# A change to a kernel

A Trainium2 kernel in raw Bass. Each change is traced through the code before it is run; then its result is given, and at the end why.

## The inputs

From the reference program:

~~~python
D_MODEL = 1024
BATCH = 1
SEQ = 512
DEPTH = 1
EPS = 1e-6
D_FF = 2816
MLA_HEADS = 8
QK_NOPE = 64
QK_ROPE = 32
V_DIM = 64
Q_LORA = 384
KV_LORA = 256
ROPE_THETA = 10000.0
DIL_PATTERNS = ((128, 1), (512, 4), (2048, 16))
DIL_GROUPS = len(DIL_PATTERNS)
DIL_HEADS_PER_GROUP = 8
DIL_HEADS = DIL_GROUPS * DIL_HEADS_PER_GROUP
DIL_HEAD_DIM = 64
MAX_DIL = max(r for _, r in DIL_PATTERNS)
NUM_BUCKETS = 32
MAX_DISTANCE = 2048
BLK = 128
MLA_WIDTH = MLA_HEADS * V_DIM
DIL_WIDTH = DIL_HEADS_PER_GROUP * DIL_HEAD_DIM
IN_SIZES = (Q_LORA, KV_LORA, QK_ROPE,
            DIL_HEADS * DIL_HEAD_DIM, DIL_HEADS * DIL_HEAD_DIM, DIL_HEADS * DIL_HEAD_DIM,
            D_MODEL, D_MODEL)
D_IN = int(sum(IN_SIZES))
IN_OFFSETS = tuple(int(v) for v in np.cumsum(IN_SIZES)[:-1])
NEG_INF = -1e30
kernel_name = "hybrid_mla_dilated_gated_macaron"
_drawn_inputs = setup_inputs
def setup_inputs(seed: int = 0) -> dict:
    key = jax.random.key(seed)
    ks = jax.random.split(key, 24)
    def w(k, shape, fan_in):
        return jax.random.normal(k, shape, jnp.float32) * (fan_in ** -0.5)
    def gain(k, shape):
        return 1.0 + 0.02 * jax.random.normal(k, shape, jnp.float32)
    x = jax.random.normal(ks[0], (BATCH, SEQ, D_MODEL), jnp.float32)
    offset = jax.random.randint(ks[1], (BATCH, 1), 0, 4096, dtype=jnp.int32)
    positions = offset + jnp.arange(SEQ, dtype=jnp.int32)[None, :]
    L = DEPTH
    return {
        "x": x,
        "positions": positions,
        "rel_bias": 0.5 * jax.random.normal(ks[2], (NUM_BUCKETS, DIL_HEADS), jnp.float32),
        "norm_final": gain(ks[3], (D_MODEL,)),
        "ffn1_norm": gain(ks[4], (L, D_MODEL)),
        "ffn1_w_gate": w(ks[5], (L, D_MODEL, D_FF), D_MODEL),
        "ffn1_w_up": w(ks[6], (L, D_MODEL, D_FF), D_MODEL),
        "ffn1_w_down": w(ks[7], (L, D_FF, D_MODEL), D_FF),
        "mix_norm": gain(ks[8], (L, D_MODEL)),
        "w_in": w(ks[9], (L, D_MODEL, D_IN), D_MODEL),
        "b_gate": 0.01 * jax.random.normal(ks[10], (L, 2 * D_MODEL), jnp.float32),
        "q_norm": gain(ks[11], (L, Q_LORA)),
        "w_uq": w(ks[12], (L, Q_LORA, MLA_HEADS * (QK_NOPE + QK_ROPE)), Q_LORA),
        "kv_norm": gain(ks[13], (L, KV_LORA)),
        "w_ukv": w(ks[14], (L, KV_LORA, MLA_HEADS * (QK_NOPE + V_DIM)), KV_LORA),
        "w_br_mla": w(ks[15], (L, MLA_WIDTH, D_MODEL), MLA_WIDTH),
        "w_br_dil": w(ks[16], (L, DIL_WIDTH, D_MODEL), DIL_WIDTH),
        "w_out": w(ks[17], (L, D_MODEL, D_MODEL), D_MODEL),
        "ffn2_norm": gain(ks[18], (L, D_MODEL)),
        "ffn2_w_gate": w(ks[19], (L, D_MODEL, D_FF), D_MODEL),
        "ffn2_w_up": w(ks[20], (L, D_MODEL, D_FF), D_MODEL),
        "ffn2_w_down": w(ks[21], (L, D_FF, D_MODEL), D_FF),
    }
def setup_inputs(seed=0):
    import zlib
    import numpy as np
    out = dict(_drawn_inputs(seed))
    spreads = {}
    factors = {'norm_final': 8.997,
     'ffn1_norm': 6.653,
     'mix_norm': 8.0,
     'b_gate': 64.0,
     'q_norm': 8.0,
     'kv_norm': 8.0,
     'ffn2_norm': 20.25}
    for name, (base, spread) in spreads.items():
        noise = np.random.default_rng([zlib.crc32(name.encode()), seed]).standard_normal(out[name].shape)
        drawn = base * np.exp(spread * noise) if base else spread * noise
        out[name] = __import__('jax').numpy.asarray(drawn.astype(out[name].dtype))
    for name, factor in factors.items():
        out[name] = (out[name] * factor).astype(out[name].dtype)
    return out
~~~

## The kernel

This version passes the check below. Parts that the changes do not touch are left out, as marked.

~~~python
import math
from contextlib import ExitStack
import concourse.bass as bass
import numpy as np
from concourse import mybir
F32 = mybir.dt.float32
F32R = mybir.dt.float32r
I32 = mybir.dt.int32
ALU = mybir.AluOpType
ACT = mybir.ActivationFunctionType
AX = mybir.AxisListType
P = 128
SEQ = 512
BLOCKS = SEQ // P
# ... lines 15 to 19 left out
MLA_HEADS, QK_NOPE, QK_ROPE, V_DIM = 8, 64, 32, 64
# ... lines 21 to 24 left out
GROUPS, GROUP_HEADS, HEAD_DIM = 3, 8, 64
PAIRS = GROUP_HEADS // 2
DIL_QKV = GROUPS * GROUP_HEADS * HEAD_DIM
# ... lines 28 to 52 left out
UP_BANKS = 4
# ... lines 54 to 56 left out
PIECES = {}
CHUNKS = {}
def _lay_out_stream():
    n = c = 0
    for name, pieces, chunks in (
        ("up1", 2 * KF, 2 * KF), ("down1", 3 * KM, KM), ("latent", 6, 6), ("mla", 2 * MLA_HEADS, 3 * MLA_HEADS),
        ("dil", 12 * PAIRS, 11 * PAIRS), ("merge", KM, 2 * KM), ("out", KM, KM),
        ("up2", 2 * KF, 2 * KF), ("down2", 3 * KM, KM),
    ):
        PIECES[name], CHUNKS[name] = n, c
        n, c = n + pieces, c + chunks
    PIECES["end"], CHUNKS["end"] = n, c
_lay_out_stream()
def first_chunk(h):
    return CHUNKS["mla"] + 3 * h
def gate_chunk(h):
    return CHUNKS["mla"] + 3 * h + 5
LATENTS = (KQ, KQ + 1, 0, 1, 2, None)
C_IDENT, C_ONES, C_EXPAND, C_FOLD = 0, P, 2 * P, 2 * P + SEQ
C_MOD = C_FOLD + SEQ
C_DIV = C_MOD + BLOCKS
C_CAUSAL = C_DIV + BLOCKS
C_FREQ = C_CAUSAL + P
C_TURN, C_PHASE, C_SIGN, C_EPS = C_FREQ + 1, C_FREQ + 2, C_FREQ + 3, C_FREQ + 4
C_END = C_FREQ + 5
G_FFN1, G_MIX, G_FFN2, G_FINAL, G_Q, G_KV = 0, KM, 2 * KM, 3 * KM, 4 * KM, 4 * KM + KQ
G_BIAS = G_KV + KKV
G_END = G_BIAS + 2 * KM
# ... lines 85 to 90 stand in the diff
    scaled = np.log(d / np.float32(exact)) / np.float32(math.log(MAX_DISTANCE / exact))
    large = exact + (scaled * np.float32(NUM_BUCKETS - exact)).astype(np.int32)
    return np.where(distance < exact, distance, np.minimum(large, NUM_BUCKETS - 1))
def shape_constants():
    c = np.zeros((P, C_END), np.float32)
    p = np.arange(P)
    j = np.arange(SEQ)
    c[:, C_IDENT:C_IDENT + P] = np.eye(P)
    c[:, C_ONES:C_ONES + P] = 1.0
    c[:, C_EXPAND:C_EXPAND + SEQ] = p[:, None] == j[None, :] // 4
    c[:, C_MOD:C_MOD + BLOCKS] = p[:, None] % 4 == np.arange(4)
    c[:, C_FOLD:C_FOLD + SEQ] = p[:, None] == (4 * (j % P) + j // P)[None, :] % P
    c[:, C_DIV:C_DIV + BLOCKS] = p[:, None] // 32 == np.arange(4)
    c[:, C_CAUSAL:C_CAUSAL + P] = np.where(p[None, :] <= p[:, None], 0.0, NEG_INF)
    freq = 1.0 / ROPE_THETA ** (np.arange(0, QK_ROPE, 2, dtype=np.float32) / np.float32(QK_ROPE))
    for row in range(QK_NOPE, P):
        c[row, C_FREQ] = freq.astype(np.float32)[row % 16]
        cosine = row < QK_DIM
        c[row, C_TURN] = 0.25 if cosine else 0.0
        c[row, C_PHASE] = math.pi / 2 if cosine else 0.0
        c[row, C_SIGN] = -1.0 if QK_DIM <= row < QK_DIM + 16 else 1.0
    c[:, C_EPS] = EPS
    onehot = np.zeros((NUM_BUCKETS, T5_END), np.float32)
    mask = np.full((GROUP_HEADS, T5_END), NEG_INF, np.float32)
    for g, stride in enumerate(STRIDES):
# ... lines 116 to 119 left out
        at = T5_AT[g] + np.arange(T5_LEN[g])
# ... lines 121 to 123 left out
def decoder_layer(nc, x_t, positions, rel_bias, gains_in, tables, onehot_in, mask_in, ffn, w_latent, w_lora_up,
                  w_mla_gates, w_dil, w_branches, w_out, skew, y_t):
# ... lines 126 to 136 left out
    def sem(name):
        return ctx.enter_context(nc.semaphore(name))
    with ctx:
# ... lines 140 to 157 left out
        stats = sb("stats", [P, 2, GROUPS, 2, 2 * BLOCKS])
        exchanged = work[:, 3, 0:6 * 4 * 2 * BLOCKS]
        weight = sb("weight", [P, GROUPS, 4 * BLOCKS])
# ... lines 161 to 169 left out
        t5_onehot = shared("t5_onehot", [NUM_BUCKETS, T5_END])
        t5_mask = shared("t5_mask", [GROUP_HEADS, T5_END])
        t5_row = shared("t5_row", [GROUP_HEADS, T5_END])
        t5_rel = shared("t5_rel", [NUM_BUCKETS, GROUPS * GROUP_HEADS])
        give_back(7)
        mixed = shared("mixed", [P, 2 * PAIRS, SEQ])
# ... lines 176 to 191 left out
        give_back(14)
        bias0 = shared("bias0", [P, GROUP_HEADS, 2 * P])
        bias12 = shared("bias12", [P, 2, GROUP_HEADS, P])
        dil_q = shared("dil_q", [P, GROUPS, SEQ])
        dil_k = shared("dil_k", [P, GROUPS, SEQ])
        dil_vt = shared("dil_vt", [P, 2, SEQ])
        dil_v = shared("dil_v", [P, GROUPS, BLOCKS, P])
        dil_p = shared("dil_p", [P, 2, 15 * P])
        give_back(7)
        merged_hi = shared("merged_hi", [P, KM, SEQ], F32R)
        merged_lo = shared("merged_lo", [P, KM, SEQ], F32R)
        give_back(2)
        give_back(3)
        bank = [ctx.enter_context(nc.psum_tensor(f"bank{i}", [P, SEQ], F32)) for i in range(8)]
        raw_loaded = [sem(f"raw_loaded{i}") for i in range(RAW)]
        hi_ready, lo_ready = sem("hi_ready"), sem("lo_ready")
        piece_done = sem("piece_done")
        inner_done, chunk_taken = sem("inner_done"), sem("chunk_taken")
        x_loaded = [sem(f"x_loaded{k}") for k in range(KM)]
        gains_loaded, scalars_loaded = sem("gains_loaded"), sem("scalars_loaded")
        zeros_ready, position_loaded = sem("zeros_ready"), sem("position_loaded")
        const_loaded, table_loaded = sem("const_loaded"), sem("table_loaded")
        act_rounded, act_split = sem("act_rounded"), sem("act_split")
        squared, sumsq_added = sem("squared"), sem("sumsq_added")
        norm_full, root_ready, rstd_ready = sem("norm_full"), sem("root_ready"), sem("rstd_ready")
        silu_ready, hid_rounded, hid_split = sem("silu_ready"), sem("hid_rounded"), sem("hid_split")
        angle_ready, rows_ready = sem("angle_ready"), sem("rows_ready")
        setup_act, setup_pe = sem("setup_act"), sem("setup_pe")
        skew_stored, bias_loaded = sem("skew_stored"), sem("bias_loaded")
        own = sem("own")
        gate_ready = sem("gate_ready")
        head_ready, mask_ready = sem("head_ready"), sem("mask_ready")
        mla_scores, mla_max, mla_exp, mla_scaled = sem("mla_scores"), sem("mla_max"), sem("mla_exp"), sem("mla_scaled")
        turned, turned_taken, pv_done = sem("turned"), sem("turned_taken"), sem("pv_done")
        mixed_taken = sem("mixed_taken")
        dil_scores, dil_taken = sem("dil_scores"), sem("dil_taken")
        dil_max, dil_exp, dil_scaled = sem("dil_max"), sem("dil_exp"), sem("dil_scaled")
        v_turned, v_taken = sem("v_turned"), sem("v_taken")
        stats_moved, weight_ready, weight_exp = sem("stats_moved"), sem("weight_ready"), sem("weight_exp")
        mixed_rounded, mixed_split = sem("mixed_rounded"), sem("mixed_split")
        merge_ready, merged_rounded, merged_split = sem("merge_ready"), sem("merged_rounded"), sem("merged_split")
        y_ready, stored = sem("y_ready"), sem("stored")
        def load(sp, s, d, source, tiles):
            if s >= RAW:
                sp.wait_ge(lo_ready, s + d - (RAW - 1))
            sp.dma_start(raw[:, s % RAW, 0:tiles * P], source).then_inc(raw_loaded[s % RAW], 16)
        def split_hi(act, s, d, tiles):
            act.wait_ge(raw_loaded[s % RAW], 16 * (s // RAW + 1) + 16 // RAW * d)
            if s >= SPLIT:
                act.wait_ge(piece_done, s + d - (SPLIT - 1))
            nc.scalar.activation(w_hi[:, s % SPLIT, 0:tiles * P], raw[:, s % RAW, 0:tiles * P],
                                 ACT.Copy).then_inc(hi_ready, 1)
        def split_lo(dve, s, d, tiles):
            dve.wait_ge(hi_ready, s + d + 1)
            nc.vector.tensor_tensor(w_lo[:, s % SPLIT, 0:tiles * P], raw[:, s % RAW, 0:tiles * P],
                                    w_hi[:, s % SPLIT, 0:tiles * P].bitcast(F32),
                                    ALU.subtract).then_inc(lo_ready, 1)
        def multiply(s, tiles, out, hi, lo, start=True, stop=True, before=None):
            last = None
            for k, t in enumerate(tiles):
# ... lines 252 to 255 left out
                first, end = start and k == 0, stop and k == len(tiles) - 1
                nc.tensor.matmul(out, a, hi(k), start=first, stop=False)
# ... lines 258 to 264 left out
        def _(sp):
            def load_up_turn(f, turn, i):
                for q in range(4):
                    if f == 0 and turn == 0 and q == 0:
                        continue
                    source = ffn[f][q % 2][bass.ds(2 * (turn + i) + q // 2, 1)]
                    load(sp, PIECES[f"up{f + 1}"] + 4 * turn + q, 4 * i, source.rearrange("a p n -> p (a n)"), TILES)
            def load_down(f):
                with sp.Fori(0, KM // 4) as i:
                    for m in range(4):
                        row = ffn[f][2][bass.ds(4 * i + m, 1)].rearrange("a p n -> p (a n)")
                        for part, (a, b) in enumerate(DOWN_PARTS):
                            load(sp, PIECES[f"down{f + 1}"] + 3 * m + part, 12 * i, row[:, a * P:b * P], b - a)
# ... lines 278 to 287 left out
            for q in range(6):
                load(sp, PIECES["latent"] + q, 0, w_latent[q], TILES)
            s = PIECES["mla"]
            load(sp, s, 0, w_lora_up[0], LORA_TILES)
            load(sp, s + 1, 0, w_mla_gates[0], TILES)
            with sp.Fori(0, PAIRS - 1) as i:
                for h in range(2):
                    up, gate = (w[bass.ds(2 * i + h + 1, 1)].rearrange("a p n -> p (a n)") for w in (w_lora_up, w_mla_gates))
                    load(sp, s + 2 + 2 * h, 4 * i, up, LORA_TILES)
                    load(sp, s + 3 + 2 * h, 4 * i, gate, TILES)
            load(sp, s + 2 * MLA_HEADS - 2, 0, w_lora_up[MLA_HEADS - 1], LORA_TILES)
            load(sp, s + 2 * MLA_HEADS - 1, 0, w_mla_gates[MLA_HEADS - 1], TILES)
            with sp.Fori(0, PAIRS) as i:
                for q in range(10):
                    load(sp, PIECES["dil"] + q, 12 * i, w_dil[bass.ds(i, 1), q].rearrange("a p n -> p (a n)"), TILES)
                last_gate = w_dil[bass.ds(i, 1), 10].rearrange("a p n -> p (a n)")
                for part in range(2):
                    load(sp, PIECES["dil"] + 10 + part, 12 * i, last_gate[:, part * HALF * P:(part + 1) * HALF * P], HALF)
            for phase, source in (("merge", w_branches), ("out", w_out)):
                with sp.Fori(0, KM // 4) as i:
                    for q in range(4):
                        load(sp, PIECES[phase] + q, 4 * i, source[bass.ds(4 * i + q, 1)].rearrange("a p n -> p (a n)"), TILES)
            load_ffn(1)
            for k in range(KM):
                sp.wait_ge(y_ready, k + 1)
                sp.dma_start(y_t[k], x[:, k, :]).then_inc(stored, 16)
            sp.wait_ge(stored, 16 * KM)
        @block.gpsimd
        def _(pool):
            pool.dma_start(position_i[QK_NOPE:P, :], positions.to_broadcast([P - QK_NOPE, SEQ])).then_inc(position_loaded, 16)
            pool.dma_start(const[:, 0:C_FREQ], tables[:, 0:C_FREQ]).then_inc(const_loaded, 16)
            pool.dma_start(t5_onehot[:, :], onehot_in).then_inc(table_loaded, 16)
# ... lines 320 to 335 stand in the diff
                pe.wait_ge(const_loaded, 16)
                pe.wait_ge(sumsq_added, k)
                nc.tensor.matmul(out, ones, source, start=True, stop=True).then_inc(norm_full, 1)
            def up_turn(f, turn, i, first=False):
                for q in range(4):
                    s = PIECES[f"up{f + 1}"] + 4 * turn + q
                    c = CHUNKS[f"up{f + 1}"] + 4 * turn + q
                    if c >= UP_BANKS:
                        free_chunk(pe, c + 4 * i, UP_BANKS)
                    pe.wait_ge(lo_ready, s + 4 * i + 1)
                    def before(k):
                        if q == 0:
                            pe.wait_ge(act_split, (0, 2 * KM + KQ + KKV)[f] + k + 1)
                        if f == 0 and q == 2 and k == 4:
                            norm(KM, sumsq[:, :], bank[7][:, :])
                    multiply(s, range(TILES), bank[c % UP_BANKS][:, :], lambda k: act_hi[:, k, :],
                             lambda k: act_lo[:, k, :], before=before if first else None).then_inc(piece_done, 1)
                    if first and f and q == 0:
                        norm(3 * KM + KQ + KKV, sumsq[:, :], bank[7][:, :])
                    if first and f == 0 and q == 2:
                        pe.wait_ge(table_loaded, 48)
                        for g in range(GROUPS):
                            last = nc.tensor.matmul(bank[4 + g][0:GROUP_HEADS, 0:T5_LEN[g]],
                                                    t5_rel[:, g * GROUP_HEADS:(g + 1) * GROUP_HEADS],
                                                    t5_onehot[:, T5_AT[g]:T5_AT[g] + T5_LEN[g]], start=True, stop=True)
                        last.then_inc(setup_pe, 1)
            def down_turn(f, turn, i):
                for m in range(4):
                    c = CHUNKS[f"down{f + 1}"] + 4 * turn + m
                    free_chunk(pe, c + 4 * i)
                    for part, (a, b) in enumerate(DOWN_PARTS):
                        s = PIECES[f"down{f + 1}"] + 12 * turn + 3 * m + part
                        pe.wait_ge(lo_ready, s + 12 * i + 1)
                        pe.wait_ge(hid_split, KF * f + b)
                        multiply(s, range(b - a), bank[c % 2][:, :], lambda k: hid_hi[:, a + k, :],
                                 lambda k: hid_lo[:, a + k, :], start=part == 0, stop=part == 2).then_inc(piece_done, 1)
            def ffn_products(f):
                up_turn(f, 0, 0, first=True)
# ... lines 374 to 377 left out
            def project(s, d, c, bank_of, before=None):
                free_chunk(pe, c)
                pe.wait_ge(lo_ready, s + d + 1)
                multiply(s, range(TILES), bank_of, lambda k: act_hi[:, k, :], lambda k: act_lo[:, k, :],
                         before=before).then_inc(piece_done, 1)
# ... lines 383 to 386 left out
            for q in range(6):
# ... lines 388 to 394 left out
                pe.wait_ge(lo_ready, PIECES["latent"] + q + 1)
                multiply(PIECES["latent"] + q, range(TILES), bank[c % UP_BANKS][:, :], lambda k: act_hi[:, k, :],
                         lambda k: act_lo[:, k, :], before=before).then_inc(piece_done, 1)
# ... lines 398 to 400 left out
            def lora(s, d, h, i):
                pe.wait_ge(lo_ready, s + d + 1)
                c = first_chunk(h)
                for part, tiles in enumerate((range(KQ, LORA_TILES), range(KQ))):
                    free_chunk(pe, c + part + 6 * i)
                    base = tiles[0]
                    multiply(s, tiles, bank[(c + part) % 2][:, :], lambda k: lat_hi[:, base + k, :],
                             lambda k: lat_lo[:, base + k, :]).then_inc(piece_done if part else inner_done, 1)
# ... lines 409 to 425 left out
            def turn_probs(h, i, part):
# ... lines 427 to 430 left out
                for key in ((0,), (1,), (2, 3))[part]:
                    for b in range(key, BLOCKS):
                        row = b * (b + 1) // 2 + key
                        last = nc.tensor.transpose(bank[5 + unit % 2][:, at:at + P], mla_p[:, row * P:(row + 1) * P], ident)
                        at += P
                last.then_inc(turned, 1)
            def attend(h, i, part):
                unit = 4 * h + 1 + part
                pe.wait_ge(turned_taken, unit + 8 * i + 1)
                row = V_DIM * (h % 2)
                at = 0
                for key in ((0,), (1,), (2, 3))[part]:
                    width = SEQ - key * P
                    last = nc.tensor.matmul(bank[7][row:row + V_DIM, key * P:SEQ], mla_v[:, key, :],
                                            probs_t[:, (3 * h + part) % 2, at:at + width],
                                            start=key == 0, stop=key == 3, skip_group_check=True)
                    at += width
                last.then_inc(pv_done, 1)
            def attention(h, i, s, d):
# ... lines 450 to 455 left out
                if h < MLA_HEADS - 1:
# ... lines 457 to 459 left out
                else:
                    c = CHUNKS["dil"]
                    project(PIECES["dil"], 0, c, bank[c % 2][:, :], turn_early)
# ... lines 463 to 465 left out
            s = PIECES["mla"]
# ... lines 467 to 470 left out
            with pe.Fori(0, PAIRS - 1) as i:
                attention(0, i, s + 2, 4 * i)
                attention(1, i, s + 4, 4 * i)
            attention(MLA_HEADS - 2, 0, s + 2 * MLA_HEADS - 2, 0)
            attention(MLA_HEADS - 1, 0, None, 0)
            def tokens(g, b):
                return slice(b * P, (b + 1) * P) if g == 0 else slice(b, SEQ, BLOCKS)
            def dil_score(g, i):
                for e in range(2):
# ... lines 480 to 482 left out
                    rows = slice(HEAD_DIM * e, HEAD_DIM * (e + 1))
                    one, two = (bank[2], bank[3]) if e == 0 else (bank[4], bank[7])
                    for b in range(BLOCKS):
                        if g == 0:
                            out = (one[:, 0:P], one[:, P:3 * P], two[:, 0:2 * P], two[:, 2 * P:SEQ])[b]
                            keys = slice(max(b - 1, 0) * P, (b + 1) * P)
                        else:
                            out, keys = one[:, b * P:(b + 1) * P], tokens(g, b)
                        last = nc.tensor.matmul(out, dil_q[rows, g, tokens(g, b)], dil_k[rows, g, keys],
# ... lines 492 to 499 left out
            def turn_dil(e, part, i):
                unit = 4 * e + part
                pe.wait_ge(turned_taken, 4 * MLA_HEADS + unit + 8 * i - 1)
# ... lines 503 to 511 left out
            def attend_dil(e, part, i):
                unit = 4 * e + part
                pe.wait_ge(turned_taken, 4 * MLA_HEADS + unit + 8 * i + 1)
                rows = slice(HEAD_DIM * e, HEAD_DIM * (e + 1))
                pt = probs_t[:, unit % 2, :]
                if part < 2:
                    for n in range(2):
                        key = 2 * part + n
                        width = min(2 * P, SEQ - key * P)
                        last = nc.tensor.matmul(bank[2][rows, key * P:key * P + width], dil_v[:, 0, key, rows],
                                                pt[:, 2 * n * P:2 * n * P + width], start=key == 0, stop=False,
                                                skip_group_check=True)
                else:
                    for b in range(BLOCKS):
                        last = nc.tensor.matmul(bank[2][rows, b:SEQ:BLOCKS], dil_v[:, part - 1, b, rows],
# ... lines 527 to 529 left out
            def dilated_pair(i, first=False):
                s, d, c, e = PIECES["dil"], 12 * i, CHUNKS["dil"], 11 * i
                def dil_project(q):
                    free_chunk(pe, c + e + (q or -1))
                    pe.wait_ge(lo_ready, s + d + q + 1)
                    multiply(s + q, range(TILES), bank[(c + q) % 2][:, :], lambda k: act_hi[:, k, :],
                             lambda k: act_lo[:, k, :]).then_inc(piece_done, 1)
# ... lines 537 to 540 left out
                def last_gate(part):
                    pe.wait_ge(lo_ready, s + d + 10 + part + 1)
                    base = part * HALF
                    multiply(s + 10 + part, range(HALF), bank[4][:, :], lambda k: act_hi[:, base + k, :],
                             lambda k: act_lo[:, base + k, :], start=part == 0, stop=part == 1,
                             before=lambda k: use(base + k - 1) if k else None).then_inc(piece_done, 1)
                if not first:
# ... lines 548 to 550 left out
                pe.wait_ge(mixed_taken, PAIRS + i)
# ... lines 552 to 585 left out
            dilated_pair(0, first=True)
            with pe.Fori(1, PAIRS) as i:
                dilated_pair(i)
            with pe.Fori(0, KM // 4) as i:
                for q in range(4):
                    s, c = PIECES["merge"] + q, CHUNKS["merge"] + 2 * q
                    pe.wait_ge(lo_ready, s + 4 * i + 1)
                    for branch in range(2):
                        base = branch * PAIRS
                        free_chunk(pe, c + branch + 8 * i)
                        last = multiply(s, range(base, base + PAIRS), bank[branch][:, :], lambda k: act_hi[:, base + k, :],
                                        lambda k: act_lo[:, base + k, :],
                                        before=(lambda k: pe.wait_ge(mixed_split, base + k + 1)) if q == 0 else None)
                        last.then_inc(piece_done if branch else inner_done, 1)
            with pe.Fori(0, KM // 4) as i:
                for q in range(4):
                    s, c = PIECES["out"] + q, CHUNKS["out"] + q
                    free_chunk(pe, c + 4 * i)
                    pe.wait_ge(lo_ready, s + 4 * i + 1)
                    multiply(s, range(TILES), bank[c % 2][:, :], lambda k: merged_hi[:, k, :], lambda k: merged_lo[:, k, :],
                             before=(lambda k: pe.wait_ge(merged_split, k + 1)) if q == 0 else None).then_inc(piece_done, 1)
# ... lines 607 to 612 left out
        def _(act):
            act.dma_start(gains[:, :], gains_in).then_inc(gains_loaded, 16)
            act.dma_start(const[:, C_FREQ:C_END], tables[:, C_FREQ:C_END]).then_inc(scalars_loaded, 16)
            def round_scaled(source, gain, hi):
                act.wait_ge(gains_loaded, 16)
                nc.scalar.activation(hi, source, ACT.Copy, scale=gain).then_inc(act_rounded, 1)
            def round_chunk(k, source, gain, hi):
                if hi is not None:
                    round_scaled(source, gain, hi)
# ... lines 622 to 624 left out
                nc.scalar.activation(square[:, :], source, ACT.Square).then_inc(squared, 1)
# ... lines 626 to 635 left out
            def up_turn(f, turn, i, first=False):
                for q in range(4):
                    s = PIECES[f"up{f + 1}"] + 4 * turn + q
                    c = CHUNKS[f"up{f + 1}"] + 4 * turn + q
                    if first:
# ... lines 641 to 648 left out
                    else:
                        nc.scalar.activation(hid_hi[:, bass.ds(2 * i + j, 1), :],
                                             work[:, 3:4, :], ACT.Copy).then_inc(hid_rounded, 1)
            def down_turn(f, turn, i, gain, final):
                for m in range(4):
                    for part in range(3):
                        s = PIECES[f"down{f + 1}"] + 12 * turn + 3 * m + part
# ... lines 656 to 660 left out
                    chunk = bass.ds(4 * i + k, 1)
# ... lines 662 to 666 left out
                    else:
                        round_chunk(4 * i + k + before, x[:, chunk, :], gains[:, bass.ds(4 * i + k + gain, 1)],
# ... lines 669 to 682 left out
            up_turn(0, 0, 0, first=True)
# ... lines 684 to 690 left out
            for q in range(6):
                s = PIECES["latent"] + q
# ... lines 693 to 712 left out
            def gate_tanh(c, k):
                act.wait_ge(chunk_taken, c + 1)
                act.wait_ge(setup_act, 1)
                nc.scalar.activation(gates[:, bass.ds(k, 1), :], work[:, 0:1, :], ACT.Tanh,
                                     bias=half_bias[:, bass.ds(k, 1)], scale=0.5).then_inc(gate_ready, 1)
# ... lines 718 to 721 left out
            def exponentials(h, i):
                for b, source in enumerate((bank[2][:, 0:P], bank[3][:, 0:2 * P], bank[2][:, P:SEQ], bank[4][:, :])):
                    if b == 0:
                        act.wait_ge(mla_max, h + 2 * i + 1)
                    row = b * (b + 1) // 2
                    nc.scalar.activation(mla_p[:, row * P:(row + b + 1) * P], source, ACT.Exp,
                                         bias=mla_stats[:, 1, b:b + 1], scale=MLA_SCALE,
                                         accum_out=mla_stats[:, 2, b:b + 1]).then_inc(mla_exp, 1)
            def take_probs(h, i):
                for part, width in enumerate((4 * P, 3 * P, 3 * P)):
# ... lines 732 to 736 left out
                    nc.scalar.copy(probs_t[:, n % 2, 0:width], bank[5 + unit % 2][:, 0:width]).then_inc(turned_taken, 1)
            def attention(h, i, s, d, following):
# ... lines 739 to 742 left out
                if h < MLA_HEADS - 1:
# ... lines 744 to 746 left out
            s = PIECES["mla"]
# ... lines 748 to 750 left out
            with act.Fori(0, PAIRS - 1) as i:
                attention(0, i, s + 2, 4 * i, (LORA_TILES, TILES))
                attention(1, i, s + 4, 4 * i, (LORA_TILES, TILES))
            attention(MLA_HEADS - 2, 0, s + 2 * MLA_HEADS - 2, 0, (TILES, 0))
            attention(MLA_HEADS - 1, 0, s + 2 * MLA_HEADS - 1, 0, (TILES, 0))
            def dil_exponentials(g, i):
                for e in range(2):
                    unit = 2 * g + e
                    act.wait_ge(dil_max, unit + 6 * i + 1)
                    for b in range(BLOCKS):
                        first, blocks = ((0, 1), (1, 2), (3, 2), (5, 2))[b] if g == 0 else (3 + 4 * g + b, 1)
                        p = dil_p[:, e, first * P:(first + blocks) * P]
# ... lines 763 to 768 left out
            def take_dil_probs(unit, i):
                width = 3 * P if unit % 4 == 1 else SEQ
                act.wait_ge(turned, 4 * MLA_HEADS + unit + 8 * i + 1)
                act.wait_ge(pv_done, 3 * MLA_HEADS + unit + 8 * i - 1)
                nc.scalar.copy(probs_t[:, unit % 2, 0:width], bank[5 + unit % 2][:, 0:width]).then_inc(turned_taken, 1)
            def dilated_pair(i, first=False):
                s, d, c, e = PIECES["dil"], 12 * i, CHUNKS["dil"], 11 * i
                for q in range(10):
                    if q or not first:
                        split_hi(act, s + q + 1, d, HALF if q == 9 else TILES)
                    if q == 0 and not first:
                        gate_tanh(c + e - 1, MLA_HEADS - 1 + 2 * i)
# ... lines 781 to 788 left out
                for unit in range(8):
                    take_dil_probs(unit, i)
                    if unit == 1:
                        gate_tanh(c + e + 9, MLA_HEADS + 2 * i)
                    if unit == 4:
                        split_hi(act, s + 12, d, TILES)
            dilated_pair(0, first=True)
            with act.Fori(1, PAIRS) as i:
                dilated_pair(i)
            act.wait_ge(piece_done, PIECES["merge"])
            for k in range(2 * PAIRS):
                if k == PAIRS:
                    gate_tanh(CHUNKS["merge"] - 1, 2 * KM - 1)
                act.wait_ge(mixed_taken, k + 1)
                nc.scalar.copy(act_hi[:, k, :], mixed[:, k, :]).then_inc(mixed_rounded, 1)
            with act.Fori(0, KM // 4) as i:
                for q in range(4):
                    split_hi(act, PIECES["merge"] + q + 1, 4 * i, TILES)
                    act.wait_ge(merge_ready, q + 4 * i + 1)
                    act.wait_ge(gains_loaded, 16)
                    nc.scalar.copy(merged_hi[:, bass.ds(4 * i + q, 1), :], work[:, 2:3, :]).then_inc(merged_rounded, 1)
            for k in range(KM):
                split_hi(act, PIECES["out"] + k + 1, 0, TILES)
                act.wait_ge(chunk_taken, CHUNKS["out"] + k + 1)
                round_chunk(2 * KM + KQ + KKV + k, x[:, k, :], gains[:, G_FFN2 + k:G_FFN2 + k + 1], act_hi[:, k, :])
            up_turn(1, 0, 0, first=True)
# ... lines 815 to 820 left out
        def _(dve):
# ... lines 822 to 832 left out
            def split_scaled(k, source, gain, hi, lo):
                dve.wait_ge(act_rounded, k + 1)
                nc.vector.scalar_tensor_tensor(out=lo, in0=source, scalar=gain, in1=hi.bitcast(F32),
                                               op0=ALU.mult, op1=ALU.subtract).then_inc(act_split, 1)
            def split_chunk(k, source, gain, hi, lo, sums, first):
                if lo is not None:
                    split_scaled(k, source, gain, hi, lo)
                dve.wait_ge(squared, k + 1)
                if first:
# ... lines 842 to 854 left out
            def rotation_angles(q):
                rows = slice(QK_NOPE, P)
                a, n = rope[rows, :], turns[rows, :]
# ... lines 858 to 861 left out
                if q == 0:
                    dve.wait_ge(position_loaded, 16)
                    dve.wait_ge(scalars_loaded, 16)
                    nc.vector.tensor_copy(n, position_i[rows, :]).then_inc(own, one())
                    dve.wait_ge(own, so_far())
                    nc.vector.tensor_scalar(a, n, const[rows, C_FREQ:C_FREQ + 1], None, ALU.mult).then_inc(own, one())
                elif q == 1:
                    dve.wait_ge(own, so_far())
                    nc.vector.tensor_scalar(n, a, 1.0 / (2 * math.pi), const[rows, C_TURN:C_TURN + 1],
# ... lines 871 to 877 left out
                else:
                    dve.wait_ge(own, so_far())
                    nc.vector.tensor_scalar(a, a, const[rows, C_PHASE:C_PHASE + 1], None, ALU.add).then_inc(own, one())
                    dve.wait_ge(own, so_far())
                    nc.vector.tensor_scalar(a, a, 3.1415925, -3.1415925, ALU.min, ALU.max).then_inc(angle_ready, 1)
            def bias_rows():
                dve.wait_ge(setup_pe, 1)
                for g in range(GROUPS):
                    at = slice(T5_AT[g], T5_AT[g] + T5_LEN[g])
                    last = nc.vector.tensor_tensor(t5_row[:, at], bank[4 + g][0:GROUP_HEADS, 0:T5_LEN[g]],
                                                   t5_mask[:, at], ALU.add)
                last.then_inc(rows_ready, 1)
            def up_turn(f, turn, i, first=False, rotate=False):
                for q in range(4):
                    s = PIECES[f"up{f + 1}"] + 4 * turn + q
# ... lines 893 to 895 left out
                    if first:
# ... lines 897 to 899 left out
                    if q % 2 == 0:
                        dve.wait_ge(piece_done, s + 4 * i + 1)
                        nc.vector.tensor_tensor(work[:, 0, :], bank[c % UP_BANKS][:, :], rstd[:, :], ALU.mult).then_inc(chunk_taken, 1)
                    else:
                        dve.wait_ge(silu_ready, hidden + 2 * i + 1)
                        nc.vector.tensor_tensor(work[:, 2, :], work[:, 1, :], rstd[:, :], ALU.mult).then_inc(own, one())
                        dve.wait_ge(piece_done, s + 4 * i + 1)
                        dve.wait_ge(own, so_far())
                        nc.vector.tensor_tensor(work[:, 3, :], bank[c % UP_BANKS][:, :], work[:, 2, :], ALU.mult).then_inc(chunk_taken, 1)
                        chunk = bass.ds(2 * i + j, 1)
# ... lines 910 to 917 left out
            def down_turn(f, turn, i, gain, final):
                for m in range(4):
                    for part in range(3):
                        s = PIECES[f"down{f + 1}"] + 12 * turn + 3 * m + part
# ... lines 922 to 926 left out
                    chunk = bass.ds(4 * i + k, 1)
                    dve.wait_ge(piece_done, s + 12 * i + 1)
# ... lines 929 to 934 left out
                    if gain is not None:
                        hi, lo, g = act_hi[:, chunk, :], act_lo[:, chunk, :], gains[:, bass.ds(4 * i + k + gain, 1)]
# ... lines 937 to 941 left out
            def gate_take(p, parity, before):
                dve.wait_ge(piece_done, p)
# ... lines 944 to 961 left out
            up_turn(0, 0, 0, first=True)
# ... lines 963 to 967 left out
            dve.wait_ge(skew_stored, 16)
# ... lines 969 to 975 left out
            s, c = PIECES["latent"], CHUNKS["latent"]
            low, high = slice(QK_NOPE, QK_DIM), slice(QK_DIM, P)
            split_lo(dve, s + 1, 0, TILES)
            for q in range(5):
# ... lines 980 to 984 left out
                dve.wait_ge(piece_done, s + q + 1)
# ... lines 986 to 995 left out
            source = bank[(c + 5) % UP_BANKS]
            dve.wait_ge(piece_done, s + 6)
            dve.wait_ge(own, so_far())
            nc.vector.tensor_tensor(mla_k[low, 0, :], source[low, :], work[low, 2, :], ALU.mult).then_inc(own, one())
            nc.vector.tensor_tensor(rotated[low, :], source[high, :], work[high, 2, :], ALU.mult).then_inc(chunk_taken, 1)
# ... lines 1001 to 1011 left out
            def take_query(h, i, parity):
                low, high = slice(QK_NOPE, QK_DIM), slice(QK_DIM, P)
# ... lines 1014 to 1020 left out
            def add_rotated(h, c):
                low = slice(QK_NOPE, QK_DIM)
# ... lines 1023 to 1029 left out
            def maxima(h, i):
                dve.wait_ge(mla_scores, h + 2 * i + 1)
                for b, source in enumerate((bank[2][:, 0:P], bank[3][:, 0:2 * P], bank[2][:, P:SEQ], bank[4][:, :])):
                    last = nc.vector.tensor_reduce(mla_stats[:, 0, b:b + 1], source, AX.X, ALU.max)
# ... lines 1034 to 1036 left out
            def normalize(h, i):
# ... lines 1038 to 1040 left out
                for b in range(BLOCKS):
                    row = b * (b + 1) // 2
                    p = mla_p[:, row * P:(row + b + 1) * P]
                    nc.vector.tensor_scalar(p, p, mla_stats[:, 3, b:b + 1], None, ALU.mult).then_inc(mla_scaled, 1)
            def take_mixed(k, units, source):
                dve.wait_ge(pv_done, units)
                nc.vector.tensor_copy(mixed[:, bass.ds(k, 1), :], source.rearrange("p (a n) -> p a n", a=1)).then_inc(mixed_taken, 1)
            def take_lora(s, d, h, i, between=None):
# ... lines 1049 to 1053 left out
                dve.wait_ge(piece_done, s + d + 1)
                take_query(h, i, (c + 1) % 2)
                add_rotated(h, c + 6 * i + 2)
            def attention(h, i, s, d, following):
                maxima(h, i)
                if h < MLA_HEADS - 1:
                    take_lora(s, d, h + 1, i, lambda: normalize(h, i))
                    split_lo(dve, s + 2, d, following[0])
                    gate_take(s + d + 2, gate_chunk(h) % 2, h + 1 + 2 * i)
                    if following[1]:
                        split_lo(dve, s + 3, d, following[1])
                else:
                    normalize(h, i)
                    split_lo(dve, s + 2, d, following[0])
                if h % 2:
                    take_mixed(h // 2 + i, 3 * h + 3 + 6 * i, bank[7][:, :])
            s = PIECES["mla"]
            take_lora(s, 0, 0, 0, query_norm_and_rotary_key)
            split_lo(dve, s + 2, 0, LORA_TILES)
            gate_take(s + 2, gate_chunk(-1) % 2, None)
            split_lo(dve, s + 3, 0, TILES)
            with dve.Fori(0, PAIRS - 1) as i:
                enter_loop(i, 2 * 2)
                attention(0, i, s + 2, 4 * i, (LORA_TILES, TILES))
                attention(1, i, s + 4, 4 * i, (LORA_TILES, TILES))
            leave_loop(PAIRS - 1)
# ... lines 1080 to 1086 stand in the diff
                    head = bass.ds(2 * i + e, 1)
                    def biased(out, source, bias):
                        return nc.vector.scalar_tensor_tensor(out=out, in0=source, scalar=DIL_SCALE, in1=bias,
                                                              op0=ALU.mult, op1=ALU.add)
                    p = dil_p[:, e, :]
                    if g == 0:
                        biased(p[:, 0:P].rearrange("p (a n) -> p a n", a=1), one[:, 0:P].rearrange("p (a n) -> p a n", a=1),
                               bias0[:, head, P:2 * P])
                        biased(p[:, P:3 * P].rearrange("p (a n) -> p a n", a=1),
                               one[:, P:3 * P].rearrange("p (a n) -> p a n", a=1), bias0[:, head, :])
                        last = biased(p[:, 3 * P:7 * P].rearrange("p (a n) -> p a n", a=2),
                                      two[:, :].rearrange("p (a n) -> p a n", a=2),
                                      bias0[:, head, :].to_broadcast([P, 2, 2 * P]))
                        spans = ((0, p[:, 0:P].rearrange("p (a n) -> p a n", a=1)),
                                 (1, p[:, P:7 * P].rearrange("p (a n) -> p a n", a=3)))
                    else:
                        first = (3 + 4 * g) * P
                        view = p[:, first:first + SEQ].rearrange("p (a n) -> p a n", a=BLOCKS)
                        last = biased(view, one[:, :].rearrange("p (a n) -> p a n", a=BLOCKS),
                                      bias12[:, g - 1, head, :].to_broadcast([P, BLOCKS, P]))
                        spans = ((0, view),)
                    last.then_inc(dil_taken, 1)
                    dve.wait_ge(dil_taken, 2 * g + e + 6 * i + 1)
                    for b, view in spans:
                        last = nc.vector.tensor_reduce(stats[:, 0, g, min(g, 1), 2 * b + e:2 * (b + view.shape[1]) + e - 1:2],
                                                       view, AX.X, ALU.max, negate=True)
                    last.then_inc(dil_max, 1)
            def take_projection(out, s, d, parity):
                dve.wait_ge(piece_done, s + d + 1)
                nc.vector.tensor_tensor(out, bank[parity][:, :], rstd[:, :], ALU.mult).then_inc(chunk_taken, 1)
            def group_weights(i):
# ... lines 1118 to 1120 left out
                for at, n, mask in ((0, 8, div), (64, 16, mod)):
                    size = n * 8
                    view = "p (r k e) -> p r k e"
                    nc.vector.tensor_tensor(
                        moved[:, at:at + size].rearrange(view, k=BLOCKS, e=2),
                        bank[7][:, at:at + size].rearrange(view, k=BLOCKS, e=2),
                        mask.rearrange("p (a k e) -> p a k e", a=1, e=1).to_broadcast([P, n, BLOCKS, 2]), ALU.mult).then_inc(own, one())
                dve.wait_ge(own, so_far())
                for t in range(2):
                    for e in range(2):
                        source = moved[:, 0:64].rearrange("p (a t k e) -> p t e a k", a=BLOCKS, t=2, e=2)[:, t, e]
                        nc.vector.tensor_reduce(stats[:, t, 0, 1, e:8:2], source, AX.X, ALU.add)
                        for g in (1, 2):
                            source = moved[:, 64:192].rearrange("p (b t g k e) -> p t g e b k", b=BLOCKS, t=2, g=2, e=2)
                            last = nc.vector.tensor_reduce(stats[:, t, g, 0, e:8:2], source[:, t, g - 1, e], AX.X, ALU.add)
# ... lines 1136 to 1143 left out
                top = neg_top[:, :].rearrange("p (a n) -> p a n", a=1).to_broadcast([P, GROUPS, 4 * BLOCKS])
                nc.vector.tensor_tensor(weight[:, :, :], top, maxima_of, ALU.subtract).then_inc(weight_ready, 1)
                dve.wait_ge(weight_exp, i + 1)
                parts = exchanged[:, 0:GROUPS * 4 * BLOCKS]
                nc.vector.tensor_tensor(parts.rearrange("p (g n) -> p g n", g=GROUPS), weight[:, :, :],
                                                    sums_of, ALU.mult).then_inc(own, one())
                dve.wait_ge(own, so_far())
                nc.vector.tensor_reduce(total[:, :], parts.rearrange("p (g n) -> p n g", g=GROUPS), AX.X, ALU.add).then_inc(own, one())
# ... lines 1152 to 1154 left out
                inverse = total[:, :].rearrange("p (a n) -> p a n", a=1).to_broadcast([P, GROUPS, 4 * BLOCKS])
                nc.vector.tensor_tensor(weight[:, :, :], weight[:, :, :], inverse, ALU.mult).then_inc(own, one())
                dve.wait_ge(own, so_far())
            def scale_probs(e):
                for g, order, b, blocks, first, width in ((0, 0, 0, 1, 0, P), (0, 0, 1, 3, P, 2 * P),
                                                          (1, 1, 0, 4, 7 * P, P), (2, 1, 0, 4, 11 * P, P)):
                    view = dil_p[:, e, first:first + blocks * width].rearrange("p (b n) -> p b n", b=blocks)
                    at = 8 * order + 2 * b + e
                    by = weight[:, g, at:at + 2 * blocks - 1:2].rearrange("p (b n) -> p b n", n=1)
                    nc.vector.tensor_tensor(view, view, by.to_broadcast([P, blocks, width]), ALU.mult).then_inc(dil_scaled, 1)
            def dilated_pair(i, first=False):
                s, d, c, e = PIECES["dil"], 12 * i, CHUNKS["dil"], 11 * i
                for q in range(12):
                    tiles = HALF if q in (9, 10) else TILES
                    if q or not first:
# ... lines 1170 to 1176 left out
                    if q == 0 and not first:
                        take_mixed(PAIRS - 1 + i, 3 * MLA_HEADS + 8 * i, bank[2][:, :])
                    if q < 9:
                        take_projection(out, s + q, d, (c + q) % 2)
                    if q == 9:
                        group_weights(i)
                        scale_probs(0)
                        gate_take(s + d + 10, (c + 9) % 2, MLA_HEADS + 2 * i)
                        scale_probs(1)
                gate_take(s + d + 12, 4, MLA_HEADS + 2 * i + 1)
            dilated_pair(0, first=True)
            with dve.Fori(1, PAIRS) as i:
                enter_loop(i - 1, 2 + 1 + 2 + 4)
                dilated_pair(i)
            leave_loop(PAIRS - 1)
            for k in range(2 * PAIRS):
                if k == PAIRS:
                    take_mixed(2 * PAIRS - 1, 3 * MLA_HEADS + 8 * PAIRS, bank[2][:, :])
# ... lines 1195 to 1197 left out
            with dve.Fori(0, KM // 4) as i:
                for q in range(4):
                    s, c = PIECES["merge"] + q, CHUNKS["merge"] + 2 * q
                    m = 4 * i + q
                    split_lo(dve, s + 1, 4 * i, TILES)
                    dve.wait_ge(inner_done, MLA_HEADS + q + 4 * i + 1)
                    nc.vector.scalar_tensor_tensor(out=work[:, 0:1, :], in0=gates[:, bass.ds(m, 1), :], scalar=1.0,
                                                   in1=bank[0][:, :].rearrange("p (a n) -> p a n", a=1),
                                                   op0=ALU.add, op1=ALU.mult).then_inc(chunk_taken, 1)
                    dve.wait_ge(piece_done, s + 4 * i + 1)
                    nc.vector.scalar_tensor_tensor(out=work[:, 1:2, :], in0=gates[:, bass.ds(m + KM, 1), :], scalar=1.0,
# ... lines 1209 to 1214 left out
                    nc.vector.tensor_tensor(merged_lo[:, bass.ds(m, 1), :], work[:, 2:3, :],
                                            merged_hi[:, bass.ds(m, 1), :].bitcast(F32), ALU.subtract).then_inc(merged_split, 1)
            clear_sums()
            with dve.Fori(0, KM // 4) as i:
                for q in range(4):
                    s, c = PIECES["out"] + q, CHUNKS["out"] + q
                    chunk = bass.ds(4 * i + q, 1)
                    split_lo(dve, s + 1, 4 * i, TILES)
                    dve.wait_ge(piece_done, s + 4 * i + 1)
# ... lines 1224 to 1227 left out
                    split_chunk(4 * i + q + 2 * KM + KQ + KKV, x[:, chunk, :], gains[:, bass.ds(4 * i + q + G_FFN2, 1)],
                                act_hi[:, chunk, :], act_lo[:, chunk, :], sumsq[:, :], False)
            up_turn(1, 0, 0, first=True)
# ... lines 1231 to 1247 left out
def kernel(**inputs):
# ... lines 1249 to 1260 left out
    for name, a in zip(("tables", "onehot", "t5_masks"), shape_constants()):
        put(name, a)
    for f in ("ffn1", "ffn2"):
        for w in ("gate", "up", "down"):
            put(f"{f}_{w}", _tiles(given[f"{f}_w_{w}"][0]))
    w_in = given["w_in"][0]
    rotary = _swapped(w_in[:, IN_ROPE:IN_Q])
    put("w_latent", _tiles(np.concatenate([w_in[:, IN_KV:IN_ROPE], w_in[:, :IN_KV], rotary, rotary], axis=1)))
    gates = _tiles(w_in[:, IN_GATES:])
    put("w_mla_gates", gates[:MLA_HEADS])
    pairs = []
    for pair in range(PAIRS):
        def heads(start, g):
            at = start + (g * GROUP_HEADS + 2 * pair) * HEAD_DIM
            return _tiles(w_in[:, at:at + 2 * HEAD_DIM])
        qk = [heads(start, g) for g in range(GROUPS) for start in (IN_Q, IN_K)]
        pairs.append(np.concatenate([*qk, *(heads(IN_V, g) for g in range(GROUPS)), gates[MLA_HEADS + 2 * pair:MLA_HEADS + 2 * pair + 2]]))
    put("w_dil", np.stack(pairs))
    up_q = given["w_uq"][0].reshape(Q_LORA, MLA_HEADS, QK_DIM)
    up_kv = _tiles(given["w_ukv"][0])
    rows = []
    for h in range(MLA_HEADS):
        query = np.concatenate([up_q[:, h, :QK_NOPE], _swapped(up_q[:, h, QK_NOPE:])], axis=1)
        rows.append(np.concatenate([_tiles(query)[0], up_kv[h]], axis=1))
    put("w_lora_up", np.stack(rows))
    put("w_branches", np.concatenate([_tiles(given["w_br_mla"][0]), _tiles(given["w_br_dil"][0])], axis=2))
# ... lines 1287 to 1293 stand in the diff
                  ffn, a["w_latent"], a["w_lora_up"], a["w_mla_gates"], a["w_dil"], a["w_branches"], a["w_out"],
                  skew, y_t)
    result = run_bass_kernel_spmd(nc, [{"in_" + n: v for n, v in arrays.items()}], core_ids=[0]).results[0]["y_t"]
    return np.ascontiguousarray(result.reshape(D_MODEL, SEQ).T).reshape(1, SEQ, D_MODEL)
~~~

## The check

Each version is built for the chip and then run in the instruction-level simulator with its race detector on. The run must end, and the outputs must be finite and agree with the reference within bounds. A version can fail by a data race, a semaphore race, a deadlock, NaN or inf, wrong values, a read of memory that it has not written, or a refusal by the build. The simulator fills memory that was never written with NaN and refuses most reads of bytes that still belong to an earlier tile.

## Change 1, to the kernel above

~~~diff
--- before.py
+++ after.py
@@ -85,6 +85,7 @@
 T5_LEN = (3 * P - 1, 2 * P - 1, 2 * P - 1)
 T5_AT = (0, T5_LEN[0], T5_LEN[0] + T5_LEN[1])
 T5_END = sum(T5_LEN)
+COPIES = 16
 def t5_bucket(distance):
     exact = NUM_BUCKETS // 2
     d = np.maximum(distance, 1).astype(np.float32)
@@ -320,16 +321,17 @@
             pool.dma_start(t5_mask[:, :], mask_in).then_inc(table_loaded, 16)
             pool.dma_start(t5_rel[:, :], rel_bias).then_inc(table_loaded, 16)
             pool.wait_ge(rows_ready, 1)
-            copies = skew.rearrange("h (p n) -> h p n", p=P)[:, :, 0:T5_END]
-            row = t5_row[:, :].rearrange("h (a n) -> h a n", a=1).to_broadcast([GROUP_HEADS, P, T5_END])
-            pool.dma_start(copies, row).then_inc(skew_stored, 16)
+            row = t5_row[:, :].rearrange("h (a n) -> h a n", a=1).to_broadcast([GROUP_HEADS, COPIES, T5_END])
+            pool.dma_start(skew.rearrange("c h n -> h c n"), row).then_inc(skew_stored, 16)
             pool.wait_ge(skew_stored, 16)
-            pool.wait_ge(mixed_taken, PAIRS)
+            pool.wait_ge(piece_done, PIECES["mla"] + 2 * MLA_HEADS - 1)
             for g, width in enumerate((2 * P, P, P)):
-                source = bass.AP(skew.tensor, T5_AT[g] + P - 1,
-                                 [[T5_END, P], [P * (T5_END + 1), GROUP_HEADS], [1, width]])
-                table = bias0[:, :, :] if g == 0 else bias12[:, g - 1, :, :]
-                pool.dma_start(table, source).then_inc(bias_loaded, 16)
+                for first in range(0, P, COPIES):
+                    source = bass.AP(skew.tensor, T5_AT[g] + P - 1 - first,
+                                     [[GROUP_HEADS * T5_END - 1, COPIES], [T5_END, GROUP_HEADS], [1, width]])
+                    rows = slice(first, first + COPIES)
+                    table = bias0[rows, :, :] if g == 0 else bias12[rows, g - 1, :, :]
+                    pool.dma_start(table, source).then_inc(bias_loaded, 16)
         @block.tensor
         def _(pe):
             def norm(k, source, out):
@@ -1080,7 +1082,7 @@
             attention(MLA_HEADS - 2, 0, s + 2 * MLA_HEADS - 2, 0, (TILES, 0))
             attention(MLA_HEADS - 1, 0, s + 2 * MLA_HEADS - 1, 0, (TILES, 0))
             def dil_maxima(g, i):
-                dve.wait_ge(bias_loaded, 16 * GROUPS)
+                dve.wait_ge(bias_loaded, 16 * (P // COPIES) * (g + 1))
                 for e in range(2):
                     dve.wait_ge(dil_scores, 2 * g + e + 6 * i + 1)
                     one, two = (bank[2], bank[3]) if e == 0 else (bank[4], bank[7])
@@ -1287,7 +1289,7 @@
     put("w_out", _tiles(given["w_out"][0]))
     nc = bacc.Bacc("TRN2", target_bir_lowering=False, num_devices=1)
     a = {n: nc.dram_tensor("in_" + n, v.shape, mybir.dt.from_np(v.dtype), kind="ExternalInput").ap() for n, v in arrays.items()}
-    skew = nc.dram_tensor("skew", (GROUP_HEADS, P * (T5_END + 1)), F32, kind="Internal").ap()
+    skew = nc.dram_tensor("skew", (COPIES, GROUP_HEADS, T5_END), F32, kind="Internal").ap()
     y_t = nc.dram_tensor("y_t", (KM, P, SEQ), F32, kind="ExternalOutput").ap()
     ffn = [[a[f"{f}_{w}"] for w in ("gate", "up", "down")] for f in ("ffn1", "ffn2")]
     decoder_layer(nc, a["x_t"], a["positions"], a["rel_bias"], a["gains"], a["tables"], a["onehot"], a["t5_masks"],
~~~

### Trace

1. The diff, in order.
 - `COPIES = 16` is a new constant.
 - Pool's store: `row` broadcasts `t5_row` to `[8, 16, 893]`, the destination is `skew.rearrange("c h n -> h c n")`, and `skew_stored` gets 16.
 - Pool's guard before the bias loads changes from `mixed_taken >= PAIRS` to `piece_done >= PIECES["mla"] + 15`.
 - Pool's loads go from 3 DMAs to 3 x 8 DMAs of 16 partitions each into `bias0` and `bias12`, all on `bias_loaded`.
 - `dil_maxima` on DVE waits for `16 * 8 * (g + 1)` instead of `48`.
 - DRAM `skew` changes shape to `(16, 8, 893)`.

2. Store shapes. `T5_LEN` is (383, 255, 255), so `T5_AT` is (0, 383, 638) and `T5_END` is 893. The source has 8 partitions, a repeat of 16, and 893 contiguous elements. The destination view walks h with step 893, c with step 7144 and n with step 1. Every element of `skew` is written once: 16 x 8 x 893 = 114304. A repeating source is allowed by the Trainium skill's DMA page; only a repeating destination is dangerous. The partition step of the source is in dim 0. `t5_row` is written under `rows_ready`, which Pool awaits first. This hunk is sound.

3. Does the diagonal read hit the right numbers? The load starts at `T5_AT[g] + 127 - first` and steps partitions by `8 * 893 - 1 = 7143`. For partition first + c and head h, the address is c*7144 + h*893 + (T5_AT + 127 - first - c). That is copy c, head h, index T5_AT + 127 - p with p = first + c. The old pattern gave p*894 + T5_AT + 127 - p within head h, which is the same index.
 - First trip, first = 0, c = 0, g = 0: indices 127 to 382, and the row has 383.
 - Middle trip, first = 64, c = 5: it starts at 58, and 127 - 69 = 58.
 - Last trip, first = 112, c = 15: it starts at 0.
 - g = 1, first = 0: 383 + 127 to 383 + 254 = 637, the last element of that table. g = 2: 765 to 892, the last element of the row.
 No unwritten byte is read, and nothing runs out of bounds.

4. Destinations. `bias0[rows, :, :]` is `[16, 8, 256]` and matches width 256; `bias12[rows, g - 1, :, :]` is `[16, 8, 128]`. Eight values of `first`, 0 to 112, cover partitions 0 to 127. The start partitions are multiples of 16, and these are DMA operands, not compute operands. Each DMA moves 128 rows, far below any descriptor bound. The values and coverage close.

5. Does the DRAM read follow the write? `pool.wait_ge(skew_stored, 16)` stands between them, and only one DMA raises that semaphore. The skill says the full 16 means the data has landed. Closed.

6. Is the earlier guard safe for the reused memory? `piece_done` is raised once per piece by PE in order. The pieces of the MLA phase alternate lora and gate: lora of head h is piece s + 2h. Lora of head 7 is piece s + 14, so `piece_done` reaches s + 15 when its last matmul ends. That is the last read of `lat_hi` and `lat_lo` by TensorE. Attention 7 still runs afterward and uses `mla_p`, `mla_v`, `probs_t` and similar buffers. Which of these share bytes with `bias0` and `bias12` is decided by lines 176 to 191, which are left out. The size is known: `bias0` is 8 KiB and `bias12` 8 KiB per partition, while five latent tiles in hi and lo would take 20 KiB. The guard's value fits a placement over the latents, but this cannot be settled from the printed lines, and no fault is charged here.

7. Now the semaphore. The writer is `pool.dma_start(table, source).then_inc(bias_loaded, 16)`, issued 24 times with no wait in between. The order is g = 0 eight times, then g = 1, then g = 2. The total is 24 x 16 = 384. The reader is `dve.wait_ge(bias_loaded, 16 * (P // COPIES) * (g + 1))`, which is 128 for g = 0, 256 for g = 1 and 384 for g = 2.
 At g = 2 the value needs every increment, so it is unambiguous. Can 128 be reached without all of group 0? At that time up to 24 DMAs may be in flight. The skill's DMA page states that each engine's last descriptor posts +1, that engines finish independently, and that with several DMAs in flight on one semaphore, later DMAs' early completions can fill the count. For instance seven group-0 DMAs give 112, and partial increments of the eighth and ninth together can supply the other 16 while the eighth is still short. The wait passes and `bias0` partitions 112 to 127 may be stale.

8. Does another wait close it? Before group 0 in `dil_maxima`, DVE also waits for `dil_scores`, which PE raises; PE's visible waits are on `lo_ready`, chunks and splits, none on `bias_loaded`. Pool does not wait between issues. Issue from one Pool queue is no help, since two DMAs through one engine are not ordered in completion. Long elapsed time between lora 7 and the first dilated scores makes the late case rare, but orders nothing.

9. Comparison with the former code: `16 * GROUPS` = 48 was the sum of all three DMAs, so no subset could meet it. The rest keeps the same discipline: `raw_loaded[s % RAW]` has one semaphore per slot of `raw`, `x_loaded[k]` has one per item, and `table_loaded` is awaited at its full 48. Partial counts over DMAs in flight are new here. For g = 1, the value 256 of 384 has the same defect.

10. Deadlock check. Pool waits on `piece_done`, which PE reaches without any bias. DVE needs 384 at most and 24 DMAs supply it. Later pairs with i > 0 ask for the same values and find them met. No hang.

11. Weighing. Addresses, shapes and the DRAM ordering hold, and the reuse guard is plausible though partly unseen. The partial waits at 128 and 256 can be met by different sets of DMA increments whatever the timing. Final values would likely be right on a typical schedule, so the expected failure is the detector's report on `bias_loaded` at the first g = 0 wait, a semaphore race rather than wrong numbers.

Verdict before the run: it fails with a semaphore race (chance of passing: 15 in 100).

### Result

The version failed with a semaphore race.

~~~text
SemaphoreRace: DVE (I-5655) waits for semaphore $138 bias_loaded >= 128, which can be met by Pool (I-670) (incremented it to 16), Pool (I-671) (incremented it to 32), Pool (I-672) (incremented it to 48), Pool (I-673) (incremented it to 64), Pool (I-674) (incremented it to 80), Pool (I-675) (incremented it to 96), Pool (I-676) (incremented it to 112), Pool (I-677) (incremented it to 128) and also by Pool (I-686) (incremented it to 272), Pool (I-687) (incremented it to 288), Pool (I-688) (incremented it to 304), Pool (I-689) (incremented it to 320), Pool (I-690) (incremented it to 336), Pool (I-691) (incremented it to 352), Pool (I-692) (incremented it to 368), Pool (I-693) (incremented it to 384): on hardware the wait may pass after either.
~~~

## Trying a fix

Step 7 found this fault: the wait for `bias_loaded >= 128` can be met by I-670 to I-677, group 0's eight loads, and also by I-686 to I-693, group 2's. A repair needs a count that only one group's loads raise, which keeps the per-group waits.

~~~diff
--- before.py
+++ after.py
@@ -219,5 +219,5 @@
         angle_ready, rows_ready = sem("angle_ready"), sem("rows_ready")
         setup_act, setup_pe = sem("setup_act"), sem("setup_pe")
-        skew_stored, bias_loaded = sem("skew_stored"), sem("bias_loaded")
+        skew_stored, bias_loaded = sem("skew_stored"), [sem(f"bias_loaded{g}") for g in range(GROUPS)]
         own = sem("own")
         gate_ready = sem("gate_ready")
@@ -332,5 +332,5 @@
                     rows = slice(first, first + COPIES)
                     table = bias0[rows, :, :] if g == 0 else bias12[rows, g - 1, :, :]
-                    pool.dma_start(table, source).then_inc(bias_loaded, 16)
+                    pool.dma_start(table, source).then_inc(bias_loaded[g], 16)
         @block.tensor
         def _(pe):
@@ -1083,5 +1083,5 @@
             attention(MLA_HEADS - 1, 0, s + 2 * MLA_HEADS - 1, 0, (TILES, 0))
             def dil_maxima(g, i):
-                dve.wait_ge(bias_loaded, 16 * (P // COPIES) * (g + 1))
+                dve.wait_ge(bias_loaded[g], 16 * (P // COPIES))
                 for e in range(2):
                     dve.wait_ge(dil_scores, 2 * g + e + 6 * i + 1)
~~~

Each semaphore receives eight increments of 16, and DVE waits for their full sum of 128, so no subset and no other group can meet it. Two more semaphores are needed, which likely fit. The remaining risks are the earlier `piece_done` guard, because the memory placement of `bias0` and `bias12` rests on left-out lines, and a left-out use of `bias_loaded`. Both look unlikely, so a pass is expected. Chance of passing: 85 in 100.

The patched version passed the check.

The passing run confirms that the race on the counts is gone and that no further fault shows; the patched version was not run on a chip. The patch cures the fault and gives up nothing of the change: the smaller loads, the earlier `piece_done` guard and the wait per group stay. The forecast's words on the placement of `bias0` and `bias12`, and on another use of `bias_loaded`, were guesses at left-out lines. The printed lines show no other place to mend. Separate counts are one repair and not the only one, as the try's "A repair needs" suggests: with one count, Pool could wait for the total so far before it issues the next group's loads.

## Why change 1 failed

The deciding rule comes from the Trainium skill's page on DMA bandwidth and descriptors: DMAs finish in no guaranteed order, and increments of a later one in flight can fill a shared count. Before the change, DVE waited for `16 * GROUPS`, the full sum of all three loads. With the staged counts a chip could read stale rows of `bias0` or of group 1's half of `bias12`; a long interval before the first use may make this rare.

The trace in hindsight. Step 7 decided it. Its example mixes partial increments of the eighth and ninth DMA, while the message names whole DMAs: the same cause in a coarser form. Step 9 correctly recounts the old 48.

Step 8 has one false phrase, "PE's visible waits are on `lo_ready`, chunks and splits". PE also waits on `turned_taken`, `mixed_taken` and `table_loaded`, among others. None of the printed ones is on `bias_loaded`, so its conclusion stands.

Step 6 rested on left-out allocation lines. The patched version keeps the guard `PIECES["mla"] + 2 * MLA_HEADS - 1`, and also the store, the addresses and the destinations of steps 2 to 4, and the check found no fault in them.

To carry over. When one wait for the total of several DMAs is split into staged waits, check that every increment that a stage does not count is ordered after its wait, or after the increments that it counts. A semaphore for each stage, awaited at its full sum, is one way to get this. A partial count over DMAs in flight together does not identify which of them landed, even when one queue issues them in order.
